# A change to a kernel

A Trainium2 kernel in raw Bass. Each change is traced through the code before it is run; then its result is given, and at the end why.

## The inputs

From the reference program:

~~~python
D_MODEL = 1024
BATCH = 1
SEQ = 1024
DEPTH = 1
DEC_BATCH = 1
DEC_SEQ = 32
PAST_LEN = 1024
CHUNK = 64
LEFT_CHUNKS = 8
BAND_PAST = LEFT_CHUNKS * CHUNK
BAND = BAND_PAST + CHUNK
D_ATTN = D_MODEL // 2
HEAD_DIM = 64
N_HEADS = D_ATTN // HEAD_DIM
REL_CLIP = 128
N_REL = 2 * REL_CLIP + 1
D_POOL = D_MODEL // 2
POOL_WINDOWS = (2, 4, 8, 16)
N_POOL_GRP = len(POOL_WINDOWS)
POOL_GRP = D_POOL // N_POOL_GRP
POOL_PAD = max(POOL_WINDOWS) - 1
N_BRANCH = 2
IN_COLS = D_POOL + 3 * D_ATTN + N_BRANCH * D_MODEL
D_FF = 2816
CONV_W = 3
PLE_DIM = 256
EPS = 1e-6
NEG_INF = -1e30
kernel_name = "hybrid_pool_chunkattn_streaming_encoder_step"
_drawn_inputs = setup_inputs
def setup_inputs(seed: int = 0) -> dict:
    key = jax.random.key(seed)
    ks = jax.random.split(key, 32)
    def nrm(k, shape, scale=1.0):
        return jax.random.normal(k, shape, jnp.float32) * scale
    n_cache_att = min(BAND_PAST, PAST_LEN)
    return {
        "x_prompt": nrm(ks[0], (BATCH, SEQ, D_MODEL)),
        "x_sample": nrm(ks[1], (DEC_BATCH, DEC_SEQ, D_MODEL)),
        "cache_pool": nrm(ks[2], (DEPTH, DEC_BATCH, POOL_PAD, D_POOL)),
        "cache_k": nrm(ks[3], (DEPTH, DEC_BATCH, n_cache_att, N_HEADS, HEAD_DIM)),
        "cache_v": nrm(ks[4], (DEPTH, DEC_BATCH, n_cache_att, N_HEADS, HEAD_DIM)),
        "cache_ffn_conv": nrm(ks[5], (DEPTH, DEC_BATCH, CONV_W - 1, D_FF)),
        "p_prompt": nrm(ks[6], (DEPTH, BATCH, SEQ, PLE_DIM)),
        "p_sample": nrm(ks[7], (DEPTH, DEC_BATCH, DEC_SEQ, PLE_DIM)),
        "g_mix": 1.0 + nrm(ks[8], (DEPTH, D_MODEL), 0.02),
        "w_in": nrm(ks[9], (DEPTH, D_MODEL, IN_COLS), D_MODEL ** -0.5),
        "b_gate": nrm(ks[10], (DEPTH, N_BRANCH * D_MODEL), 0.02),
        "w_pool_grp": nrm(ks[11], (DEPTH, N_POOL_GRP, POOL_GRP, POOL_GRP), POOL_GRP ** -0.5),
        "pool_scale": 1.0 + nrm(ks[12], (DEPTH, D_POOL), 0.02),
        "rel_bias": nrm(ks[13], (DEPTH, N_HEADS, N_REL), 0.5),
        "w_pool_proj": nrm(ks[14], (DEPTH, D_POOL, D_MODEL), D_POOL ** -0.5),
        "w_attn_proj": nrm(ks[15], (DEPTH, D_ATTN, D_MODEL), D_ATTN ** -0.5),
        "w_out": nrm(ks[16], (DEPTH, D_MODEL, D_MODEL), D_MODEL ** -0.5),
        "g_ffn": 1.0 + nrm(ks[17], (DEPTH, D_MODEL), 0.02),
        "w_up": nrm(ks[18], (DEPTH, D_MODEL, 2 * D_FF), D_MODEL ** -0.5),
        "w_dw": nrm(ks[19], (DEPTH, CONV_W, D_FF), CONV_W ** -0.5),
        "b_dw": nrm(ks[20], (DEPTH, D_FF), 0.02),
        "w_down": nrm(ks[21], (DEPTH, D_FF, D_MODEL), D_FF ** -0.5),
        "g_ple": 1.0 + nrm(ks[22], (DEPTH, D_MODEL), 0.02),
        "w_ple": nrm(ks[23], (DEPTH, PLE_DIM, D_MODEL), PLE_DIM ** -0.5),
        "w_ple_gate": nrm(ks[24], (DEPTH, D_MODEL, D_MODEL), D_MODEL ** -0.5),
        "g_final": 1.0 + nrm(ks[25], (D_MODEL,), 0.02),
    }
def setup_inputs(seed=0):
    import zlib
    import numpy as np
    out = dict(_drawn_inputs(seed))
    spreads = {}
    factors = {'g_mix': 2.901,
     'b_gate': 8.0,
     'pool_scale': 6.29,
     'g_ffn': 7.713,
     'b_dw': 16.109,
     'g_ple': 200.0,
     'g_final': 21.464,
     'cache_k': 6.64,
     'cache_v': 5.557,
     'p_prompt': 3.446,
     'p_sample': 3.397,
     'w_ple': 3.37,
     'w_ple_gate': 4.854}
    for name, (base, spread) in spreads.items():
        noise = np.random.default_rng([zlib.crc32(name.encode()), seed]).standard_normal(out[name].shape)
        drawn = base * np.exp(spread * noise) if base else spread * noise
        out[name] = __import__('jax').numpy.asarray(drawn.astype(out[name].dtype))
    for name, factor in factors.items():
        out[name] = (out[name] * factor).astype(out[name].dtype)
    return out
~~~

## The kernel

This version passes the check below. Parts that the changes do not touch are left out, as marked.

~~~python
from contextlib import ExitStack
import numpy as np
import concourse.bass as bass
from concourse import mybir
ALU = mybir.AluOpType
ACT = mybir.ActivationFunctionType
F32 = mybir.dt.float32
F32R = mybir.dt.float32r
P = 128
D_MODEL = 1024
SEQ = 1024
NEW = 32
# ... lines 13 to 31 left out
FT = FF // P
# ... lines 33 to 43 left out
S_OUT = S_GATE + 3 * KT
S_FFN = S_OUT + KT
S_PLE = S_FFN
S_PGATE = S_PLE + 2
STREAM = S_PGATE + KT
FFN_TILES = 6 * GROUPS
TILES = STREAM + FFN_TILES
U_ORDER = (3, 2, 1, 0)
GATE_TILES = ("G0p G0a G1p G1a G2p G2a G3p G3a G4p P0 P1 P2 G4a P3 G5p G5a P4 G6p G6a P5 G7p G7a P6 P7").split()
GATE_STEPS = ("G2p D0 G2a D1 G3p D2 G3a D3 G4p P0 P1 P2 G4a P3 G5p G5a P4 G6p G6a P5 G7p G7a P6 P7").split()
FILL = 4
S_JOB = S_GATE + FILL
J_FIRST = 1
def gate_jobs():
    jobs, n = {}, J_FIRST
    for step in GATE_STEPS:
        jobs[step] = n
        n += 2 if step[0] == "P" else 1
    return jobs, n
JOB, J_OUT = gate_jobs()
def gate_tile(name):
    return S_GATE + GATE_TILES.index(name)
OUT_ORDER = (0, 4, 1, 5, 2, 6, 3, 7)
HT = T // 2
HW = HT // 2
HK = KT // 2
PRODUCTS = 7
ROLES = {"U": "XVXWXVX", "H": "XVXVXWX"}
OPERANDS = {"U": (0, 1, 2, 5, 4, 6, 3), "H": (0, 1, 2, 6, 4, 5, 3)}
COPY_OF = {"U": {2: 1, 4: 3, 5: 2}, "H": {2: 1, 3: 2, 4: 3}}
PIECE_HALF = {"U": (1, None, None, 2, 0, 1, 3), "H": (1, None, None, 1, 0, 2, 3)}
PIECE_SUM = {"U": {1: 1, 2: 3, 4: 2, 5: 4}, "H": {1: 1, 2: 3, 3: 4, 4: 2}}
FREES = {"U": (2, 0, 1, 3), "H": (1, 0, 2, 3), "D": (2, 0, 1, 3), "Z": (2, 0, 1, 3)}
HALVES = FREES["D"]
PIECES_DOWN = 4
UNITS = CH * KT
Z_PIECES = (("D", 0), ("D", 1), ("E", 0), ("D", 2), ("E", 1), ("D", 3), ("E", 2), ("E", 3))
FRAMES = [("U", 0), ("U", 1)]
for _g in range(1, GROUPS - 1):
    FRAMES += [("U", 2 * _g), ("D", _g - 1), ("U", 2 * _g + 1)]
FRAMES += [("U", FT - 2), ("U", FT - 1), ("D", GROUPS - 2), ("Z", GROUPS - 1)]
FRAMES += [("H", FT + _r) for _r in range(KT // 2)]
MIXED = []
for _kind in "DDDDDDEDEEDDEDEEDDEEEEEE":
    _first = sum(_k == _kind for _k, _u in MIXED)
    MIXED += [(_kind, _first), (_kind, _first + 1)]
def counts(*parts):
    return {name: n + 1 for n, name in enumerate(sum(parts, []))}
def rows(name):
    return [name + str(i) for i in range(HK)]
def cycle(*names):
    return [n + str(i) for i in range(HK) for n in names]
GATE_OPERAND = {"B11": 0, "T1": 1, "T2": 2, "T4": 3, "T3": 4, "B21": 5, "B22": 6}
FFN_SUMS = counts(cycle("T1", "T3", "T2", "T4"))
FFN_HIGH = counts(cycle("T1", "B11", "T2", "T3", "T4")[:17], rows("B21"), ["T23", "T33"], rows("B22"), ["T43"])
FFN_LOW = counts(cycle("T1", "B11", "T2", "T3", "T4")[:17], ["T23"], rows("B21"), ["T33"], rows("B22"), ["T43"])
GATE_SUMS = counts(("T10 T11 T13 T12 T30 T31 T20 T21 T41 T40 T32 T33 T22 T23 "
                "T42 T43").split())
GATE_HIGH = counts(("B111 T10 B110 B112 B113 T11 T12 T30 T20 T41 T13 B210 T21 B211 "
                "B213 T40 T22 T32 T23 B212 B222 T43 T33 B221 B220 T42 B223 T31").split())
GATE_LOW = counts(("T10 B111 B110 B112 B113 T11 T12 T41 T30 T20 T13 T40 B222 T22 "
                "B211 B212 T21 B220 B210 T23 T31 T42 B223 B221 T33 T43 T32 B213").split())
class Frame:
    def __init__(self, kind, n, piece, event, read, before):
        self.kind, self.n, self.piece, self.event, self.read, self.before = kind, n, piece, event, read, before
        self.pieces, self.events, self.reads, self.loads = {
            "U": (PRODUCTS, PRODUCTS, 4, 1), "H": (PRODUCTS, PRODUCTS, 4, 1),
            "D": (PIECES_DOWN, UNITS, UNITS, 1), "Z": (2 * PIECES_DOWN, 2 * UNITS, UNITS // 2, 2)}[kind]
        self.x = (3 if n % 2 == 0 else 0) if kind in "UH" else before.x
        self.load = before.load + before.loads if before is not None else 0
# ... lines 114 to 119 left out
def frames_of_ffn():
    out, piece, event, read = [], 0, 0, 0
    for kind, n in FRAMES:
        f = Frame(kind, n, piece, event, read, out[-1] if out else None)
        out.append(f)
        piece, event, read = piece + f.pieces, event + f.events, read + f.reads
    return out, piece, event, read
FRAME, PIECES, EVENTS, READS = frames_of_ffn()
UP = {f.n: f for f in FRAME if f.kind in "UH"}
DOWN = {f.n: f for f in FRAME if f.kind in "DZ"}
LAST = DOWN[GROUPS - 1]
def piece_event(q):
    for fr in FRAME:
        if q < fr.piece + fr.pieces:
            i = q - fr.piece
            if fr.kind == "Z":
                return fr.event + MIXED.index((Z_PIECES[i][0], 6 * Z_PIECES[i][1] + 5)) + 1
# ... lines 137 to 139 left out
def free_product(fr, i):
# ... lines 141 to 143 left out
    if fr.before is None or not fr.opens(i):
# ... lines 145 to 147 left out
    if fr.before.kind == "H":
# ... lines 149 to 156 left out
ORDER = ("aR", "bR", "aL", "bL")
# ... lines 158 to 162 left out
def sums_upto(r, name):
    n = 4 * r + ORDER.index(name) + 1
    return sum(summed(k // 4, ORDER[k % 4]) for k in range(n))
# ... lines 166 to 177 left out
def tile_at(s):
    if s >= S_FFN:
        return s + FFN_TILES
    if s >= S_OUT:
        return S_OUT + OUT_ORDER[s - S_OUT]
    if s >= S_GATE:
        name = GATE_TILES[s - S_GATE]
        return S_GATE + 3 * int(name[1]) + {"Gp": 0, "Ga": 1, "P": 2}[name[0] + name[2:]]
    if 3 <= s < 3 + PAIRS:
        return 4 * U_ORDER[s - 3] + 3
    if s >= 3:
        s -= PAIRS
    return 4 * (s // 3) + (2, 1, 0)[s % 3]
# ... lines 191 to 214 left out
def slot_turns():
# ... lines 216 to 222 left out
    for m in range(SLOTS):
# ... lines 224 to 226 left out
        if m % OTILES in VT_SLOTS and m // OTILES + 1 < PAIRS:
            turn(("V", m // OTILES + 1, VT_SLOTS.index(m % OTILES)), TURN_BANKS[0], "dve")
    return turns
TURN = slot_turns()
def build(nc, xT, pT, w_stream, w_group, relr, g_cols, bias_cols, pool_cols, dw_cols, ckT, cv, cpoolT, cconvT,
          o_y, o_pool_p, o_pool_s, o_k, o_v, o_conv):
    ctx = ExitStack()
    with ctx:
# ... lines 235 to 237 left out
        TB = T * 4
# ... lines 239 to 281 left out
        for k in range(PRODUCTS):
            b = RB + 4 * k * TB if k < 5 else R0 + 4 * (k - 5) * TB
            op_hi.append(at(f"op_hi{k}", [HK, HT], F32R, b))
            op_lo.append(at(f"op_lo{k}", [HK, HT], F32R, b + 2 * TB))
            op_sums.append(at(f"op_sum{k}", [HK, HT], F32, b + 2 * TB))
# ... lines 287 to 297 left out
        ple = at("ple", [KT, T], F32, R0 + 8 * TB)
# ... lines 299 to 329 left out
        wg_raw = at("wg_raw", [PAIRS * P], F32, RB + 4 * TB)
        wg_hi = at("wg_hi", [PAIRS * P], F32R, RB + 4 * TB + PAIRS * P * 4)
        wg_lo = at("wg_lo", [PAIRS * P], F32R, RB + 4 * TB + 2 * PAIRS * P * 4)
        assert 4 * TB + 3 * PAIRS * P * 4 <= PAIR_BYTES
        gate_ring = [at(f"gate{k}", [T], F32, RU + k * TB) for k in range(4)]
        u_row = at("u_row", [PAIRS, UW], F32, RU)
        def gate_of(j):
            if j < 2:
                return merged[:, 2 * j, :], merged[:, 2 * j + 1, :]
            if j == 2:
                return merged[:, 6, :], merged[:, 7, :]
            return gate_ring[2 * (1 - j % 2)][:], gate_ring[2 * (1 - j % 2) + 1][:]
        ps = ctx.enter_context(nc.psum_tensor("ps", [P, 8 * 512], F32))
        squares = [rms[:], tmp[:, 0:T], acc[:]]
        def job_set(n):
            return ps[:, (n % 2) * 1536:(n % 2) * 1536 + 1536].rearrange("p (c n) -> p c n", c=CH)[:, :, 0:CW]
        def by_chunk(ap):
            return ap.rearrange("p (c n) -> p c n", c=CH)
        def bank(n, width=512):
            return ps[:, n * 512:n * 512 + width]
        ps_s = [ps[:, 2 * 512:2 * 512 + BAND], ps[:, 4 * 512:4 * 512 + BAND]]
        def ps_turn(n):
            return bank(n.bank) if n.bank != 7 else ps[:, 7 * 512 + P:8 * 512]
        ps_o = bank(7, P)
        def region(fr, i, c):
            return bank(2 * fr.region(i) + c, HW)
        def product_out(fr, i):
            r = fr.region(i)
# ... lines 358 to 363 stand in the diff
            return w_lo[q // 2 % 2][:, q % 2 * HK * P:(q % 2 + 1) * HK * P]
        def piece_total(q):
            return w_sum[q // 2 % 2][:, q % 2 * HK * P:(q % 2 + 1) * HK * P]
        def second_total(fr):
            return spare_half[:, 0:HK * P] if fr.kind == "U" else piece_total(fr.piece + 2)
        stage_h = {"aL": tmp[:, 0:HT], "aR": tmp[:, HT:T], "bR": spare_half[:]}
        def two_banks(n):
            return ps[:, n * 1024:(n + 1) * 1024].rearrange("p (c n) -> p c n", c=2)[:, :, 0:HW]
        def quarter(r, name):
            half = slice(0, HT) if name[1] == "L" else slice(HT, T)
            x = UP[FT + r].x
            place = two_banks({"aR": 2, "aL": 1, "bL": x, "bR": 3 - x}[name])
            return 2 * r + (name[0] == "b"), half, place
        def scaled_row(i):
            return ple[:, 6 + i, :] if i < 2 else p_raw[:, i - 2, :]
        def square_of(n):
            return rms[:] if n // KT == 2 and n % 2 == 1 or n == 2 * KT - 1 else tmp[:, 0:T]
        def mid_slot(f):
            return 3 if f == FT - 1 else f % 3
        ps_norm = [bank(6, CW), bank(7, CW), bank(6, CW)]
        def sem(name):
            return ctx.enter_context(nc.semaphore(name))
        w_loaded = [sem("w_loaded0"), sem("w_loaded1")]
        w_hi_done = sem("w_hi_done")
        w_split = sem("w_split")
        tile_done = sem("tile_done")
        part_done = sem("part_done")
# ... lines 391 to 436 left out
        half_loaded = [sem(f"half_loaded{h}") for h in range(4)]
        piece_sum = sem("piece_sum")
        piece_hi_done = sem("piece_hi_done")
        piece_split = sem("piece_split")
# ... lines 441 to 463 left out
        h_mul = sem("h_mul")
# ... lines 465 to 475 left out
        def _(sp):
            def load_tile(s, k, first=False):
                if not first:
                    sp.wait_ge(w_split, s - 1)
                sp.dma_start(w_raw[k][:], w_stream[tile_at(s)]).then_inc(w_loaded[k], 16)
            def load_pair(j):
                if j >= 2:
                    sp.wait_ge(s_read, 2 * OTILES * (j - 1))
                    sp.wait_ge(pv_done, OTILES * (j - 1))
                sp.dma_start(ck_sb[j % 2][:], ckT[j]).then_inc(pair_loaded[j % 2], 16)
                sp.dma_start(cv_sb[j % 2][:], cv[j]).then_inc(pair_loaded[j % 2], 16)
                sp.dma_start(bias_sb[j % 2][:], bass.AP(line_dram.tensor, 2 * j * P * LINE + P - 1,
                                                           [[LINE - 1, P], [P * LINE, 2], [1, BAND]])).then_inc(pair_loaded[j % 2], 16)
            def store_kv(j):
                sp.wait_ge(chunk_read, pair_chunks(j) - CH)
                sp.dma_start(o_v[j], vT[j % 2][:, SEQ - PAST:T]).then_inc(kv_stored, 16)
                sp.dma_start(o_k[j], kT[j % 2][:, SEQ - PAST:T]).then_inc(kv_stored, 16)
            sp.dma_start(g_sb[:], g_cols).then_inc(consts_loaded, 16)
            sp.dma_start(x_in[:, 0, :], xT[0]).then_inc(x_loaded[0], 16)
            load_tile(0, 0, first=True)
            sp.dma_start(line[0:2 * PAIRS, LINE - N_REL:LINE], relr).then_inc(line_loaded, 16)
            for k in range(1, KT):
                sp.dma_start(x_in[:, k, :], xT[k]).then_inc(x_loaded[k], 16)
                if k == 3:
                    load_tile(1, 1, first=True)
            sp.wait_ge(line_made, 1)
            sp.dma_start(line_row, line[0:2 * PAIRS, :]).then_inc(line_stored, 16)
            load_tile(2, 0)
            load_tile(3, 1)
            sp.wait_ge(line_stored, 16)
            sp.dma_start(line_dram, line_row[:, None, :].broadcast_to([2 * PAIRS, P, LINE])).then_inc(line_spread, 16)
            for dst, src in ((gate_b[:], bias_cols), (pool_sc[:], pool_cols), (dw[:], dw_cols),
                             (conv_hist[:], cconvT)):
                sp.dma_start(dst, src).then_inc(consts_loaded, 16)
            for g in range(PAIRS):
                sp.dma_start(u_row[:, g, SAMPLE_U - HIST:SAMPLE_U], cpoolT[g]).then_inc(pool_hist_loaded, 16)
            sp.wait_ge(line_spread, 16)
            load_pair(0)
            for s in range(4, 8):
                load_tile(s, s % 2)
            for j in range(PAIRS):
                store_kv(j)
                if j + 1 < PAIRS:
                    load_pair(j + 1)
                for s in range(3 * j + 8, 3 * j + 11):
                    load_tile(s, s % 2)
            sp.wait_ge(s_read, 2 * OTILES * (PAIRS - 1))
            sp.wait_ge(pv_done, OTILES * (PAIRS - 1))
            sp.dma_start(wg_raw[:], w_group).then_inc(group_loaded, 16)
            for s in range(3 * PAIRS + 8, S_FFN):
                load_tile(s, s % 2)
            sp.wait_ge(w_split, S_FFN)
            def half_free(j, fr):
                sp.wait_ge(piece_split, fr.piece + fr.pieces - PIECES_DOWN + j + 1)
            def half_of(tile, n):
                return w_stream[tile][:, n * HK * P:(n + 1) * HK * P]
            def load_half(h, src):
                sp.dma_start(half_raw(h), src).then_inc(half_loaded[h], 16)
            def mixed_half(i):
# ... lines 535 to 541 stand in the diff
                    if fr.kind == "U":
                        load_half(h, half_of(up_tile(fr.n, n), h // 2))
                    elif fr.kind == "H":
                        load_half(h, half_of(tile_at(S_PGATE + 2 * (fr.n - FT) + n), h // 2))
                    elif fr.kind == "D":
                        load_half(h, half_of(down_tile(fr.n, i // 2), i % 2))
                    else:
                        load_half(h, mixed_half(i))
                if fr.kind == "Z":
                    for i, h in enumerate(HALVES):
                        sp.wait_ge(piece_split, fr.piece + i + 1)
                        load_half(h, mixed_half(4 + i))
                if fr is DOWN[GROUPS - 2]:
                    sp.wait_ge(ffn_done, UP[FT - 1].event + PRODUCTS)
                    sp.dma_start(p_raw[:], pT).then_inc(p_loaded, 16)
            for k in range(POOL_RIGHT):
                sp.wait_ge(y_pool, k + 1)
                sp.dma_start(o_y[k][:, HT:T], x_res[:, k, HT:T]).then_inc(stored, 16)
            for k in range(POOL_LEFT):
                sp.wait_ge(y_pool, POOL_RIGHT + k + 1)
                sp.dma_start(o_y[k][:, 0:HT], x_res[:, k, 0:HT]).then_inc(stored, 16)
        n_consts = 4 + sum(WINDOWS)
        @block.gpsimd
        def _(pool):
            def split(s, i, k, free, count):
                pool.wait_ge(w_loaded[k], 16 * i + 16)
                pool.wait_ge(free, count)
                pool.tensor_tensor(w_hi[k][:], w_raw[k][:], zero[:].broadcast_to([P, KT * P]), ALU.add).then_inc(w_hi_done, 1)
                pool.wait_ge(w_hi_done, s + 1)
                pool.tensor_tensor(w_lo[k][:], w_raw[k][:], w_hi[k][:].bitcast(F32), ALU.subtract).then_inc(w_split, 1)
            pool.memset(ones[:], 1.0).then_inc(consts_made, 1)
            pool.memset(ident[:], 0.0).then_inc(consts_made, 1)
            pool.wait_ge(consts_made, 2)
            pool.affine_select(out=ident[:], in_=ident[:], compare_op=ALU.not_equal, fill=1.0, base=0,
                               pattern=[[-1, P]], channel_multiplier=1).then_inc(consts_made, 1)
            pool.memset(zero[:], 0.0).then_inc(consts_made, 1)
            for g, w in enumerate(WINDOWS):
                for c in range(w - 1):
                    pool.memset(inv_cnt[:, g, c:c + 1], 1.0 / (c + 1)).then_inc(consts_made, 1)
                pool.memset(inv_cnt[:, g, w - 1:PAD], 1.0 / w).then_inc(consts_made, 1)
            pool.wait_ge(consts_made, n_consts)
            pool.wait_ge(w_split, 2)
            pool.wait_ge(acc_done, KT - 1)
            for s in range(2, S_JOB + 2):
                split(s, s // 2, s % 2, chunk_done, CH * (s - 1))
            with pool.Fori(S_JOB // 2 + 1, S_FFN // 2) as i:
                for k in range(2):
                    split(2 * i + k, i, k, tile_done, 2 * i + k - 1 - S_JOB)
            def slot_free(q):
                if q < 4:
                    pool.wait_ge(tile_done, S_FFN - 1 + q // 2 - S_JOB)
                else:
                    pool.wait_ge(ffn_done, piece_event(q - 4))
            def piece_low(q, x):
                pool.wait_ge(piece_hi_done, q + 1)
                pool.tensor_tensor(piece_lo(q), x, piece_hi(q).bitcast(F32), ALU.subtract).then_inc(piece_split, 1)
            def half_in(h, fr, again=0):
# ... lines 599 to 605 stand in the diff
                half_in(3, fr)
                slot_free(q + 1)
                pool.tensor_tensor(total1, a21, a22, ALU.add).then_inc(piece_sum, 1)
# ... lines 609 to 627 stand in the diff
                elif fr.kind == "D":
                    for i, h in enumerate(HALVES):
                        piece_low(fr.piece + i, half_raw(h))
                else:
                    for i in range(fr.pieces):
                        piece_low(fr.piece + i, half_raw(HALVES[i % 4]))
            pool.wait_ge(row_scaled, POOL_LEFT)
            pool.wait_ge(rms_kept, 1)
            for k in range(POOL_RIGHT):
                pool.tensor_tensor(x_res[:, k, HT:T], x_res[:, k, HT:T], rms[:, HT:T], ALU.mult).then_inc(y_pool, 1)
            pool.wait_ge(rms_kept, 2)
            for k in range(POOL_LEFT):
                pool.tensor_tensor(x_res[:, k, 0:HT], x_res[:, k, 0:HT], rms[:, 0:HT], ALU.mult).then_inc(y_pool, 1)
        @block.tensor
        def _(pe):
            def three(out, w_h, w_l, x_h, x_l, first, last):
                for n, (w, x) in enumerate(((w_h, x_h), (w_h, x_l), (w_l, x_h))):
                    for c in range(CH):
                        mm = pe.matmul(out[:, c, :], w, x[:, c * CW:(c + 1) * CW],
                                       start=first and n == 0, stop=last and n == 2)
                return mm
            def chunk_part(s, d, b0, b1):
                c = d % CH
                out = bank(bank_of(d), CW)
                k = s % 2
                for b in range(b0, b1):
                    col = slice(b * P, (b + 1) * P)
# ... lines 655 to 659 left out
            def product(job, k, x_h, x_l, x0=0, w0=0, n=KT, ready=None):
                if job[0] > J_FIRST:
                    pe.wait_ge(evacuated, job[1])
                for b in range(n):
                    if ready is not None:
# ... lines 665 to 692 left out
            def bank_ready(n):
                if n.previous is not None:
# ... lines 695 to 757 left out
            def values(m):
# ... lines 759 to 767 left out
                for b in range(nb):
# ... lines 769 to 771 left out
                    for h in range(2):
# ... lines 773 to 776 left out
                        elif b < PAST // P:
# ... lines 778 to 787 left out
            for m in range(SLOTS):
# ... lines 789 to 800 left out
                if t in VT_SLOTS and j < PAIRS:
                    pe.wait_ge(chunk_read, pair_chunks(j) - 2 * CH)
                    turn_value(j, VT_SLOTS.index(t))
# ... lines 804 to 823 left out
            for step in GATE_STEPS:
                if step[0] == "D":
                    pooled(int(step[1]))
                elif step[0] == "G":
# ... lines 828 to 834 left out
            def lows(table, first, name):
                return [first + table[name + str(b)] for b in range(HK)]
            def up(f, i, ready=None):
                fr = UP[f]
                q = fr.piece + i
                w_h, w_l = piece_hi(q), piece_lo(q)
                pe.wait_ge(piece_split, q + 1)
# ... lines 842 to 845 left out
                if fr.before is LAST and fr.opens(i):
                    banks = [LAST.unit_bank(s) // 2 for s in range(len(MIXED) - 8, len(MIXED))]
                    s = len(MIXED) - 8 + banks.index(fr.region(i))
# ... lines 849 to 852 left out
                if fr.kind == "H" and f > FT and i == 0:
                    pe.wait_ge(h_added, 4 * (f - FT) - 2)
                if fr.kind == "H" and f > FT and i in (1, 5):
                    pe.wait_ge(h_acc, sums_upto(f - FT - 1, "aR" if i == 1 else "aL"))
                if fr.kind == "H" and f > FT and i == 5:
# ... lines 858 to 861 left out
                for b in range(HK):
                    if ready is not None:
                        pe.wait_ge(op_split, ready[b])
                    col = slice(b * P, (b + 1) * P)
                    for n, (w, part) in enumerate(((w_h, op_hi), (w_h, op_lo), (w_l, op_hi))):
                        for c in range(2):
                            mm = pe.matmul(region(fr, i, c), w[:, col], part[x][:, b, c * HW:(c + 1) * HW],
                                           start=opens and b == 0 and n == 0, stop=b == HK - 1 and n == 2,
# ... lines 870 to 874 left out
            def down(g):
                fr = DOWN[g]
                pe.wait_ge(mid_split, 2 * g + 2)
                for u in range(UNITS):
                    m, c = u // CH, u % CH
                    q = fr.piece + m // 2
                    if u % (2 * CH) == 0:
                        pe.wait_ge(piece_split, q + 1)
# ... lines 883 to 891 left out
            def mixed():
# ... lines 893 to 895 left out
                for s, (kind, u) in enumerate(MIXED):
                    q = fr.piece + Z_PIECES.index((kind, u // 6))
                    if u % 6 == 0:
                        pe.wait_ge(piece_split, q + 1)
                    if s < 8:
                        pe.wait_ge(ffn_read, fr.read + s - 7)
                    elif MIXED[s - 8][0] == "D":
# ... lines 903 to 929 left out
            for fr in FRAME[1:]:
                if fr.kind == "D":
                    down(fr.n)
                elif fr.kind == "Z":
                    mixed()
                elif fr.n == FT:
# ... lines 936 to 963 left out
            last_norm(HT, right, ple[:, KT - 2, :], False, False)
            last_norm(HT, right, ple[:, KT - 1, :], False, True).then_inc(norm_done, 1)
            pe.wait_ge(h_sq, 2 * KT - 1)
            last_norm(0, left, ple[:, KT - 2, :], False, False)
            pe.wait_ge(h_sq, 2 * KT)
            last_norm(0, left, ple[:, KT - 1, :], False, True).then_inc(norm_done, 1)
        @block.scalar
        def _(act):
# ... lines 972 to 1005 left out
            for g in U_ORDER:
                i = U_ORDER.index(g)
# ... lines 1008 to 1087 left out
                pooled_hi(g)
                if g + 1 < PAIRS:
                    difference_hi(g + 1)
            for j in range(4, KT):
                sigmoid(j, 0)
                sigmoid(j, 1)
            act.wait_ge(tile_done, gate_tile("G7a") + 1 - S_JOB)
            for k in range(KT):
                if k == KT - 1:
                    act.wait_ge(tile_done, gate_tile("P7") + 1 - S_JOB)
                    for m in range(KT):
                        act.dma_start(x_res[:, m, :], xT[m]).then_inc(x_again[m], 16)
                act.wait_ge(merged_ready, k + 1)
                act.activation(m_hi[:, k, :], merged[:, k, :], ACT.Copy).then_inc(m_hi_done, 1)
            act.wait_ge(m_split, KT)
            issued = [0]
            def pieces_upto(count):
                while issued[0] < min(count, PIECES):
                    q = issued[0]
                    fr = next(fr for fr in FRAME if q < fr.piece + fr.pieces)
                    i = q - fr.piece
                    h = PIECE_HALF[fr.kind][i] if fr.kind in "UH" else HALVES[i % 4]
                    if fr.kind in "UH" and i in PIECE_SUM[fr.kind]:
                        act.wait_ge(piece_sum, up_sums(fr) + PIECE_SUM[fr.kind][i])
                    else:
                        act.wait_ge(half_loaded[h], 16 * (fr.load + (i // 4 if fr.kind == "Z" else 0)) + 16)
                    if h is not None or fr.kind == "U" and i == 2:
                        if q < 4:
# ... lines 1116 to 1122 stand in the diff
                if which is None:
                    act.wait_ge(op_sum, count)
                    act.activation(op_hi[k][:, i, :], op_sums[k][:, i, :], ACT.Copy).then_inc(op_hi_done, 1)
                else:
                    act.activation(op_hi[k][:, i, :], x, ACT.Copy, scale=g_col(gain, which)).then_inc(op_hi_done, 1)
            def halves(ap):
                return ap.rearrange("p (c n) -> p c n", c=2)
            rest = SEQ - HT - HW
            a_right = [a_row[:, 2 + HT:2 + HT + HW], a_row[:, 2 + HT + HW:2 + SEQ], a_row[:, SAMPLE_A:AW]]
            def copy_p1(f):
                act.wait_ge(ffn_done, UP[f].event + 1)
                if f >= 2:
                    act.wait_ge(mid_split, f - 1)
                act.activation(halves(b_row[f % 2][:, 0:HT]), product_out(UP[f], 0), ACT.Copy).then_inc(ffn_copied, 1)
            def copy_p5(f):
                act.wait_ge(ffn_done, UP[f].event + 2)
                act.activation(halves(b_row[f % 2][:, HT:T]), product_out(UP[f], 1), ACT.Copy).then_inc(ffn_copied, 1)
            def copy_u2(f):
                act.wait_ge(ffn_done, UP[f].event + 3)
                if f > 0:
                    act.wait_ge(conv_done, f)
                    act.wait_ge(conv_kept, f)
                else:
                    act.wait_ge(acc_done, 2 * (KT - 1) - 1)
                u2 = product_out(UP[f], 2)
                act.activation(a_right[0], u2[:, 0, :], ACT.Copy)
                act.activation(a_right[1], u2[:, 1, 0:rest], ACT.Copy)
                act.activation(a_right[2], u2[:, 1, rest:HW], ACT.Copy).then_inc(ffn_copied, 1)
# ... lines 1151 to 1154 left out
            for n, k in enumerate(OUT_ORDER):
# ... lines 1156 to 1165 left out
                else:
                    if n == KT - 1:
                        for j in range(HK):
                            if j == 2:
                                copy_p1(0)
                            op_high(5, j, x_res[:, HK + j, 0:HT], HK + j, 0)
# ... lines 1172 to 1181 left out
            act.wait_ge(op_sum, FFN_SUMS[f"T2{HK - 1}"])
            square(x_res[:, OUT_ORDER[KT - 1], :], KT + KT - 1)
            pieces_upto(6)
            op_high(6, 0, x_res[:, HK, HT:T], HK, 0)
            op_high(6, 1, x_res[:, HK + 1, HT:T], HK + 1, 0)
            copy_u2(0)
            op_high(6, 2, x_res[:, HK + 2, HT:T], HK + 2, 0)
            op_high(6, 3, x_res[:, HK + 3, HT:T], HK + 3, 0)
            pieces_upto(7)
            op_high(3, HK - 1, None, None, FFN_SUMS[f"T4{HK - 1}"])
# ... lines 1192 to 1209 left out
            def ffn_mid_hi(f):
                act.wait_ge(mid_ready, f + 1)
                if f == FT - 1:
                    act.wait_ge(ffn_done, UP[f].event + PRODUCTS)
                elif f >= 3:
# ... lines 1215 to 1217 left out
            for fr in FRAME[1:FRAME.index(LAST)]:
                pieces_upto(fr.piece + 4)
                if fr.kind == "U":
                    if pending is not None:
                        ffn_conv0(pending)
                    copy_p1(fr.n)
                    pieces_upto(fr.piece + 5)
                    copy_p5(fr.n)
                    pieces_upto(fr.piece + 6)
                    if pending is not None:
                        ffn_gelu(pending)
                    copy_u2(fr.n)
                    pieces_upto(fr.piece + 7)
                    if pending is not None:
                        ffn_mid_hi(pending)
                    pending = fr.n
                else:
                    if pending is not None:
                        ffn_conv0(pending)
                        pieces_upto(fr.piece + 5)
# ... lines 1238 to 1244 left out
                pieces_upto(fr.piece + fr.pieces + 3)
# ... lines 1246 to 1248 left out
            def ple_out(k):
                s = MIXED.index(("E", 2 * k))
                b = LAST.unit_bank(s)
                row = ple[:].rearrange("p k t -> p (k t)")[:, k * 2 * CW:(k + 1) * 2 * CW]
# ... lines 1253 to 1264 left out
            def high(name, i):
# ... lines 1266 to 1269 left out
                elif name[0] == "B":
                    act.wait_ge(ffn_read, tile_read(HK + i))
                    act.wait_ge(ffn_done, LAST.event + (len(MIXED) if name == "B22" else MIXED.index(("D", UNITS - 1)) + 1))
                    op_high(k, i, x_res[:, HK + i, HT:T] if name == "B22" else x_res[:, HK + i, 0:HT], HK + i, 0, gain=2)
                else:
                    op_high(k, i, None, None, summed2 + GATE_SUMS[name + str(i)])
            gate0, gate1 = UP[FT].piece, UP[FT + 1].piece
            pieces_upto(LAST.piece + 4)
# ... lines 1278 to 1282 left out
            pieces_upto(LAST.piece + 5)
# ... lines 1284 to 1288 left out
            pieces_upto(LAST.piece + 6)
# ... lines 1290 to 1298 left out
            pieces_upto(LAST.piece + 7)
            ple_out(1)
            ple_out(2)
            pieces_upto(LAST.piece + 8)
# ... lines 1303 to 1335 left out
            def copy_h(r, name, i):
                fr = UP[FT + r]
                act.wait_ge(ffn_done, fr.event + i + 1)
                if r > 0:
                    act.wait_ge(ffn_read, fr.before.read + ORDER.index(name) + 1)
                elif name == "bR":
# ... lines 1342 to 1345 left out
            def sigmoid_h(r, name):
                place = quarter(r, name)[2]
                if name == "bL":
                    act.wait_ge(ffn_read, UP[FT + r].read + 4)
                else:
                    act.wait_ge(h_scaled, 3 * r + ORDER.index(name) + 1)
                act.activation(place, place, ACT.Sigmoid).then_inc(h_open, 1)
            def square_h(r, name):
                k, half, place = quarter(r, name)
                act.wait_ge(h_added, 4 * r + ORDER.index(name) + 1)
# ... lines 1356 to 1359 left out
                elif name == "bR" or r == KT // 2 - 1:
                    act.activation(halves(ple[:, k, half]), x, ACT.Square).then_inc(h_sq, 1)
                else:
                    act.activation(place, x, ACT.Square).then_inc(h_sq, 1)
            copy_h(0, "aL", 0)
# ... lines 1365 to 1384 left out
            sigmoid_h(0, "aL")
            copy_h(1, "aL", 0)
# ... lines 1387 to 1393 left out
            square_h(0, "aL")
# ... lines 1395 to 1401 left out
            for r in range(1, KT // 2):
                q = UP[FT + r].piece
                if r > 1:
                    pieces_upto(q + 4)
                    square_h(r - 1, "bR")
                    copy_h(r, "aL", 0)
                    sigmoid_h(r - 1, "bL")
                    square_h(r - 1, "aL")
# ... lines 1410 to 1423 left out
                sigmoid_h(r, "aL")
# ... lines 1425 to 1433 left out
            square_h(r, "aL")
# ... lines 1435 to 1449 left out
        def _(dve):
            def g_col(which, k):
                return g_sb[:, which * KT + k:which * KT + k + 1]
            def input_lo(dst_hi, dst_lo, x, which, k, n):
                dve.wait_ge(hi_done, n + 1)
                dve.scalar_tensor_tensor(out=dst_lo[:, k, :], in0=x[:, k, :], scalar=g_col(which, k),
                                         in1=dst_hi[:, k, :].bitcast(F32), op0=ALU.mult, op1=ALU.subtract
# ... lines 1457 to 1468 left out
            def first_w_lo(k):
                dve.wait_ge(w_hi_done, k + 1)
                dve.tensor_tensor(w_lo[k][:], w_raw[k][:], w_hi[k][:].bitcast(F32), ALU.subtract).then_inc(w_split, 1)
# ... lines 1472 to 1490 left out
            def chunk_out(dst, d, factor=None):
                cols = slice(d % CH * CW, (d % CH + 1) * CW)
                dve.wait_ge(chunk_done, d + 1)
                if factor is None:
# ... lines 1495 to 1520 left out
            def average(g, i, chain):
# ... lines 1522 to 1537 left out
                dve.tensor_tensor(u[:, PAD:2 * PAD], part[:, 0:PAD], u[:, PAD:2 * PAD], ALU.subtract)
                for lo, hi in ((2 * PAD, PAD + SEQ), (SAMPLE_U, UW)):
                    ins = dve.scalar_tensor_tensor(out=u[:, lo:hi], in0=win[:, lo:hi], scalar=1.0 / w,
                                                   in1=u[:, lo:hi], op0=ALU.mult, op1=ALU.subtract)
# ... lines 1542 to 1603 left out
            def output_lo(m):
# ... lines 1605 to 1607 left out
                dve.tensor_tensor(at_lo[:, j, t * P:t * P + rows], ps_o[:, 0:rows],
                                  at_hi[:, j, t * P:t * P + rows].bitcast(F32), ALU.subtract).then_inc(o_read, 1)
            def slot_chunk(d):
# ... lines 1611 to 1615 left out
                else:
# ... lines 1617 to 1621 left out
                    elif kind == 1:
# ... lines 1623 to 1625 left out
            for m in range(SLOTS):
# ... lines 1627 to 1642 left out
                if t in VT_SLOTS and j < PAIRS:
                    value_out(j, VT_SLOTS.index(t))
# ... lines 1645 to 1651 left out
            dve.tensor_tensor(wg_lo[:], wg_raw[:], wg_hi[:].bitcast(F32), ALU.subtract).then_inc(group_split, 1)
            def difference_lo(g):
                dve.wait_ge(d_hi_done, g + 1)
                for dst, src in ((slice(0, SEQ), slice(PAD, PAD + SEQ)), (slice(SEQ, T), slice(SAMPLE_U, UW))):
                    ins = dve.tensor_tensor(d_lo[:, dst], u_row[:, g, src], d_hi[:, dst].bitcast(F32), ALU.subtract)
# ... lines 1657 to 1661 left out
            def pooled_lo(g):
                dve.wait_ge(y_hi_done, g + 1)
                dve.scalar_tensor_tensor(out=by_chunk(y_lo[:, g, :]), in0=job_set(JOB[f"D{g}"]),
                                         scalar=pool_sc[:, g:g + 1], in1=by_chunk(y_hi[:, g, :].bitcast(F32)),
                                         op0=ALU.mult, op1=ALU.subtract).then_inc(evacuated, 1)
# ... lines 1667 to 1678 left out
            def merged_lo(k):
                dve.wait_ge(m_hi_done, k + 1)
                dve.tensor_tensor(m_lo[:, k, :], merged[:, k, :], m_hi[:, k, :].bitcast(F32), ALU.subtract
# ... lines 1682 to 1711 left out
            def op_add(k, i, out, x, which, y, op, gain=1):
                if which is None:
# ... lines 1714 to 1717 left out
            def op_low(k, i, high, x=None, which=None, gain=1):
                dve.wait_ge(op_hi_done, high)
                hi = op_hi[k][:, i, :].bitcast(F32)
                if which is None:
                    dve.tensor_tensor(op_lo[k][:, i, :], op_sums[k][:, i, :], hi, ALU.subtract).then_inc(op_split, 1)
                else:
                    dve.scalar_tensor_tensor(out=op_lo[k][:, i, :], in0=x, scalar=g_col(gain, which), in1=hi,
                                             op0=ALU.mult, op1=ALU.subtract).then_inc(op_split, 1)
            def op_sum_at(k, i):
                return op_sums[k][:, i, :]
            for n, k in enumerate(OUT_ORDER):
# ... lines 1729 to 1734 left out
                if n % 2 == 0:
                    dve.wait_ge(y_made, i + 1)
                    op_add(1, i, op_sum_at(1, i), rms[:, HT:T], None, rms[:, 0:HT], ALU.subtract)
                    op_low(1, i, FFN_HIGH[f"T1{i}"])
                    op_low(0, i, FFN_HIGH[f"B11{i}"], left, k)
                else:
                    op_add(4, i, op_sum_at(4, i), right, k, rms[:, HT:T], ALU.subtract)
# ... lines 1742 to 1744 left out
                    op_add(3, i, op_sum_at(3, i), left, k, op_sum_at(2, i), ALU.subtract)
# ... lines 1746 to 1756 left out
            def up_done(f, i):
                dve.wait_ge(ffn_done, UP[f].event + i + 1)
            def own(f, n):
                dve.wait_ge(ffn_read, UP[f].read + n)
# ... lines 1761 to 1765 left out
            def read_p2(f):
# ... lines 1767 to 1771 left out
                dve.tensor_tensor(a_left, b_part(f, False), product_out(UP[f], 3), ALU.add).then_inc(ffn_read, 1)
            def read_u3(f):
                up_done(f, 4)
                copied(f, 2)
                dve.tensor_tensor(b_part(f, True), b_part(f, True), product_out(UP[f], 4), ALU.add).then_inc(ffn_read, 1)
            def read_p3(f):
                up_done(f, 5)
                copied(f, 3)
                x = product_out(UP[f], 5)
# ... lines 1781 to 1791 left out
            def read_u4(f):
                up_done(f, 6)
                own(f, 3)
                dve.tensor_tensor(b_part(f, False), product_out(UP[f], 6), halves(rms[:, 0:HT]), ALU.mult).then_inc(ffn_read, 1)
# ... lines 1796 to 1810 left out
            def ffn_lo(f):
                dve.wait_ge(mid_ready, f + 1)
                dve.wait_ge(mid_hi_done, f + 1)
                dve.tensor_tensor(mid_lo[mid_slot(f)][:], b_row[f % 2][:], mid_hi[mid_slot(f)][:].bitcast(F32), ALU.subtract
# ... lines 1815 to 1821 left out
            def down_pair(r):
                dve.wait_ge(ffn_done, LAST.event + MIXED.index(("D", 2 * r)) + 2)
                x = x_res[:].rearrange("p k t -> p (k t)")[:, 2 * r * CW:(2 * r + 2) * CW].rearrange("p (c n) -> p c n", c=2)
                b = LAST.unit_bank(MIXED.index(("D", 2 * r)))
# ... lines 1826 to 1832 left out
            for i in range(HK):
                op_low(5, i, FFN_HIGH[f"B21{i}"], x_res[:, HK + i, 0:HT], HK + i)
            op_low(4, HK - 1, FFN_HIGH[f"T3{HK - 1}"])
# ... lines 1836 to 1839 left out
            for i in range(HK):
                op_low(6, i, FFN_HIGH[f"B22{i}"], x_res[:, HK + i, HT:T], HK + i)
            op_low(3, HK - 1, FFN_HIGH[f"T4{HK - 1}"])
# ... lines 1843 to 1850 left out
            def low_p():
                for k in range(2):
                    dve.wait_ge(p_hi_done, k + 1)
                    dve.tensor_tensor(p_lo[:, k, :], p_raw[:, k, :], p_hi[:, k, :].bitcast(F32), ALU.subtract
                                      ).then_inc(p_split, 1)
            def up_frame(f, pending):
                if pending is not None:
# ... lines 1858 to 1866 left out
            def down_frame(g, pending):
                if pending is not None:
                    scale_b(pending)
                    read_u4(pending)
                for u in range(UNITS):
                    down_add(g, u)
                    if pending is not None:
# ... lines 1874 to 1882 left out
            for fr in FRAME[1:FRAME.index(LAST)]:
                if fr.kind == "U":
# ... lines 1885 to 1891 left out
            def gate_sum(name, i):
                k, m, y = GATE_OPERAND[name], HK + i, scaled_row(i)
                if name in ("T1", "T3"):
                    dve.wait_ge(y_made, HK + y_order.index(i) + 1)
                if name in ("T3", "T4"):
                    dve.wait_ge(ffn_read, tile_read(m))
                if name == "T1":
                    op_add(k, i, op_sum_at(k, i), y[:, HT:T], None, y[:, 0:HT], ALU.subtract)
                elif name == "T3":
                    op_add(k, i, op_sum_at(k, i), x_res[:, m, HT:T], m, y[:, HT:T], ALU.subtract, 2)
                elif name == "T2":
                    dve.wait_ge(op_sum, summed2 + GATE_SUMS[f"T3{i}"])
                    op_add(k, i, op_sum_at(k, i), op_sum_at(4, i), None, y[:, 0:HT], ALU.add)
                else:
                    dve.wait_ge(op_sum, summed2 + GATE_SUMS[f"T2{i}"])
                    op_add(k, i, op_sum_at(k, i), x_res[:, m, 0:HT], m, op_sum_at(2, i), ALU.subtract, 2)
            def gate_low(name, i):
# ... lines 1909 to 1911 left out
                elif name == "B11":
                    op_low(k, i, n, x_res[:, i, 0:HT], i, 2)
                elif name == "B22":
                    op_low(k, i, n, x_res[:, HK + i, HT:T], HK + i, 2)
                else:
                    dve.wait_ge(op_sum, summed2 + max(GATE_SUMS[t + str(j)] for t in ("T1", "T2", "T3") for j in (2, 3)))
                    op_low(k, i, n, x_res[:, HK + i, 0:HT], HK + i, 2)
            def read_h(r, name):
                k, half, place = quarter(r, name)
                fr = UP[FT + r]
# ... lines 1922 to 1925 left out
                i, c = {"aR": (3, 3), "bR": (4, 2), "aL": (5, 1)}[name]
# ... lines 1927 to 1931 left out
            def scale_h(r, name):
                k, half, place = quarter(r, name)
                own(FT + r, ORDER.index(name) + 1)
                dve.tensor_tensor(place, place, halves(rms[:, half]), ALU.mult).then_inc(h_scaled, 1)
            def mul_h(r, name):
                k, half, place = quarter(r, name)
                n = 4 * r + ORDER.index(name) + 1
                dve.wait_ge(h_open, n)
                dve.tensor_tensor(place, place, halves(ple[:, k, half]), ALU.mult).then_inc(h_mul, 1)
            def add_h(r, name):
                k, half, place = quarter(r, name)
                dve.wait_ge(h_mul, 4 * r + ORDER.index(name) + 1)
                x = halves(x_res[:, k, half])
                dve.tensor_tensor(x, place, x, ALU.add).then_inc(h_added, 1)
            def acc_h(r, name):
                k, half, place = quarter(r, name)
                if summed(r, name):
                    n = sums_upto(r, name)
                    dve.wait_ge(h_sq, 4 * r + ORDER.index(name) + 1)
                    if n > 1:
                        dve.wait_ge(h_acc, n - 1)
                    sq = halves(ple[:, k, half]) if name == "bR" or r == KT // 2 - 1 else place
# ... lines 1954 to 2030 left out
            read_h(0, "aL")
            scale_h(0, "aL")
            read_h(0, "bL")
            mul_h(0, "aL")
            acc_h(0, "bR")
            add_h(0, "aL")
# ... lines 2037 to 2039 left out
            for r in range(1, KT // 2):
# ... lines 2041 to 2049 left out
                read_h(r, "aL")
                scale_h(r, "aL")
                acc_h(r, "bR")
                if r < KT // 2 - 1:
                    mul_h(r, "aL")
                    add_h(r, "aL")
                    read_h(r, "bL")
                    acc_h(r, "aL")
                else:
                    read_h(r, "bL")
                    mul_h(r, "aL")
                    add_h(r, "aL")
# ... lines 2062 to 2157 left out
~~~

## The check

Each version is built for the chip and then run in the instruction-level simulator with its race detector on. The run must end, and the outputs must be finite and agree with the reference within bounds. A version can fail by a data race, a semaphore race, a deadlock, NaN or inf, wrong values, a read of memory that it has not written, or a refusal by the build. The simulator fills memory that was never written with NaN and refuses most reads of bytes that still belong to an earlier tile.

## Change 1, to the kernel above

~~~diff
--- before.py
+++ after.py
@@ -358,6 +358,12 @@
             return ps[:, r * 1024:r * 1024 + 1024].rearrange("p (c n) -> p c n", c=2)[:, :, 0:HW]
         def half_raw(h):
             return w_raw[(1, 0, 0, 1)[h]][:, (0, 0, 1, 1)[h] * HK * P:((0, 0, 1, 1)[h] + 1) * HK * P]
+        def raw_of(h, fr):
+            if h == 3 and far_a22(fr):
+                return ple[:, 2 * (fr.n - FT) - 4, 0:HK * P]
+            return half_raw(h)
+        def far_a22(fr):
+            return fr.kind == "H" and fr.n - FT > 1
         def piece_hi(q):
             return w_hi[q // 2 % 2][:, q % 2 * HK * P:(q % 2 + 1) * HK * P]
         def piece_lo(q):
@@ -535,7 +541,12 @@
                 kind, j = Z_PIECES[i]
                 return half_of(down_tile(GROUPS - 1, j // 2) if kind == "D" else tile_at(S_PLE + j // 2), j % 2)
             for fr in FRAME:
+                if far_a22(fr):
+                    sp.wait_ge(h_mul, 4 * (fr.n - FT - 2) + ORDER.index("aL") + 1)
+                    sp.dma_start(raw_of(3, fr), half_of(tile_at(S_PGATE + 2 * (fr.n - FT) + 1), 1)).then_inc(half_loaded[3], 16)
                 for i, h in enumerate(FREES[fr.before.kind] if fr.before is not None else HALVES):
+                    if h == 3 and far_a22(fr):
+                        continue
                     if fr.before is not None:
                         half_free(i, fr.before)
                     n = (1, 0, 0, 1)[h]
@@ -599,7 +610,7 @@
                 pool.wait_ge(half_loaded[h], 16 * (fr.load + again) + 16)
             def up_pieces(fr):
                 q, sums = fr.piece, up_sums(fr)
-                a21, a11, a12, a22 = (half_raw(h) for h in range(4))
+                a21, a11, a12, a22 = (raw_of(h, fr) for h in range(4))
                 total1, total2 = piece_total(q + 1), second_total(fr)
                 piece_low(q, a11)
                 half_in(0, fr)
@@ -609,19 +620,29 @@
                 pool.wait_ge(piece_sum, sums + 1)
                 pool.tensor_tensor(a21, a11, a21, ALU.subtract).then_inc(piece_sum, 1)
                 if fr.kind == "H":
+                    piece_low(q + 1, total1)
                     slot_free(q + 2)
-                elif fr.n > 0:
-                    pool.wait_ge(piece_split, UP[fr.n - 1].piece + 3)
-                pool.tensor_tensor(total2, total1, a11, ALU.subtract).then_inc(piece_sum, 1)
-                pool.wait_ge(piece_sum, sums + 3)
-                piece_low(q + 1, total1)
-                half_in(2, fr)
-                pool.wait_ge(piece_split, q + 1)
-                pool.tensor_tensor(a11, a12, total2, ALU.subtract).then_inc(piece_sum, 1)
-                pool.wait_ge(piece_sum, sums + 4)
-                piece_low(q + 2, total2)
+                    pool.wait_ge(piece_sum, sums + 2)
+                    pool.tensor_tensor(total2, a22, a21, ALU.subtract).then_inc(piece_sum, 1)
+                    half_in(2, fr)
+                    pool.wait_ge(piece_split, q + 1)
+                    pool.wait_ge(piece_sum, sums + 3)
+                    piece_low(q + 2, total2)
+                    pool.tensor_tensor(a11, a12, total2, ALU.subtract).then_inc(piece_sum, 1)
+                    pool.wait_ge(piece_sum, sums + 4)
+                else:
+                    if fr.n > 0:
+                        pool.wait_ge(piece_split, UP[fr.n - 1].piece + 3)
+                    pool.tensor_tensor(total2, total1, a11, ALU.subtract).then_inc(piece_sum, 1)
+                    pool.wait_ge(piece_sum, sums + 3)
+                    piece_low(q + 1, total1)
+                    half_in(2, fr)
+                    pool.wait_ge(piece_split, q + 1)
+                    pool.tensor_tensor(a11, a12, total2, ALU.subtract).then_inc(piece_sum, 1)
+                    pool.wait_ge(piece_sum, sums + 4)
+                    piece_low(q + 2, total2)
                 for i in range(3, PRODUCTS):
-                    piece_low(q + i, half_raw(PIECE_HALF[fr.kind][i]))
+                    piece_low(q + i, raw_of(PIECE_HALF[fr.kind][i], fr))
             for fr in FRAME:
                 if fr.kind in "UH":
                     up_pieces(fr)
@@ -1116,7 +1137,7 @@
                             act.wait_ge(tile_done, S_FFN - 1 + q // 2 - S_JOB)
                         else:
                             act.wait_ge(ffn_done, piece_event(q - 4))
-                    x = half_raw(h) if h is not None else second_total(fr) if i == 2 else piece_total(q)
+                    x = raw_of(h, fr) if h is not None else second_total(fr) if i == 2 else piece_total(q)
                     act.activation(piece_hi(q), x, ACT.Copy).then_inc(piece_hi_done, 1)
                     issued[0] += 1
             def op_high(k, i, x, which, count, gain=1):
~~~

### Trace

1. The hunks, in order.
   - Helpers: `far_a22(fr)` holds for H frames with r = fr.n - FT > 1, so r = 2 and 3. `raw_of(3, fr)` is then `ple[:, 2r-4, 0:HK*P]`, row 0 or row 2. Everywhere else it is `half_raw(h)`.
   - SP: for r = 2, 3 a wait on `h_mul`, one DMA into that row with `half_loaded[3]` += 16, and a `continue` for h = 3.
   - GpSimd: a22 comes from `raw_of`. The H branch moves `piece_low(q + 1)` ahead of sum 3, computes `total2` as `a22 - a21`, and moves `piece_low(q + 2)` ahead of sum 4. The U branch keeps its old order.
   - The last GpSimd loop and the ACT `pieces_upto` read through `raw_of`.

2. Algebra of sum 3. Sum 1 is total1 = a21 + a22, and sum 2 turns a21 into a11 - a21. The new line gives a22 - (a11 - a21) = a21 + a22 - a11, which equals the old total1 - a11. Only fp32 rounding differs. `PIECE_SUM["H"]` = {1:1, 2:3, 3:4, 4:2} still matches: total1 is sum 1, total2 sum 3, the new a11 sum 4, the new a21 sum 2.

3. Waits inside the H branch. Could a different Q7 core or a late write give stale data? `pool.wait_ge(piece_sum, sums + 2)` stands before the read of the new a21. `half_in(3, fr)` came before sum 1, so a22 is present. total2 is written after `slot_free(q + 2)` and read after `sums + 3`. Sum 4 overwrites a11, whose readers are ACT's hi of q, `piece_low(q)` and sum 2. The wait on `piece_split` at q+1 covers the first two, since that split waited for the hi, and `sums + 2` covers the third. The `sums + 4` wait precedes the split of piece 3, which reads a11. Hazards closed.

4. Can the new order lock GpSimd and ACT? `piece_low(q + 1)` waits for `piece_hi_done` q+2. ACT makes that after `piece_sum` sums+1, already issued. ACT's piece 2 then waits for sums+3, which needs only `slot_free(q + 2)`, i.e. the product of piece q-2 in the previous frame. The old code had that same wait earlier. `piece_low(q + 2)` needs hi q+3, which needs sum 3, issued before it. ACT's piece 3 needs sum 4, issued after that split, and the split does not need piece 3. No cycle.
   Writes to `piece_lo(q+1)` are still behind `slot_free(q + 1)`, and those to `piece_lo(q+2)` behind `slot_free(q + 2)`.

5. Size and content of the new place. HK*P = 4*128 = 512 fp32, and T = 1024 + 32 = 1056, so HT = 528. Columns 0:512 lie in the left half of a row. A half tile is [128, 512], so shapes agree, and an SBUF row is legal for DMA, GpSimd and ACT. `op_hi[6]` with its low part takes R0+4TB to R0+8TB, so `ple` at R0+8TB does not meet it.

6. Is row 0 still wanted when the r = 2 load starts? The reader is `mul_h(0, "aL")`, with k = 0 and the left half. The wait is h_mul >= 4*0 + 2 + 1 = 3, the count `add_h(0, "aL")` itself uses. For r = 3, row 2 left belongs to `mul_h(1, "aL")`, and the wait is 4*1 + 2 + 1 = 7. The earlier writer, `ple_out`, stands on ACT before the sigmoid that `mul_h` waits for.
   Later printed writes into `ple` by `square_h` are the right half of odd rows (bR) and all of rows 6 and 7 (r = 3). `last_norm` reads rows 6 and 7. Neither touches row 0 or 2 left. One branch of `square_h` and the final scaling are left out.

7. SP order and deadlock. H2's load waits for h_mul 3, i.e. quarter aL of H0. On ACT `sigmoid_h(0, "aL")` stands before `copy_h(1, "aL", 0)`, and the H2 pieces first appear in print at `pieces_upto(q + 4)` of trip r = 2. H1's loads were all issued before SP reaches this wait. H3's load waits for h_mul 7, after H2's four loads are issued. Apart from the wait on h_mul 3 for the one into `ple`, those need only splits of H1 through its piece 5. SP has no other duty that these waits delay except later loads.

8. Semaphore reuse: does dropping `half_free(3, ...)` let H3's increments on `half_loaded[3]` mix with H2's? The Trainium skill's DMA page warns that two DMAs in flight on one semaphore can meet a wait early. The wait in question is `half_in(3, H2)`. On DVE, trip r = 1 prints `scale_h(r, "aL")`, then `acc_h(r, "bR")`, then `mul_h(r, "aL")`. `acc_h(1, "bR")` waits for h_sq >= 6, so for `square_h(1, "bR")`. ACT issues that in trip r = 2, after `pieces_upto(q + 4)`. Piece 1 of H2 there waits for sum 1, which GpSimd issued after `half_in(3, H2)`. So h_mul 7 follows that wait, provided `summed(1, "bR")` holds; its body is left out.
   This chain also rechecks step 7 for a cycle: h_mul 7 now needs H2's pieces 0 to 3, whose loads precede the H3 wait. It closes.

9. The same question for H2 against H1. h_mul 3 follows `sigmoid_h(0, "aL")`. `copy_h(1, "aL", 0)` is the very next ACT line and needs product 0 of H1, so at least H1's first piece copy stands in the left-out lines before the sigmoid. Later trips take four pieces at that point. With four, piece 1 waits for sum 1 and so for `half_in(3, H1)`. The exact count is not printed.
   ACT's own direct wait on `half_loaded[3]` is for piece 6. If H2's DMA adds to the count by then, H1's data had already landed by the GpSimd wait, so the value is only larger.

10. The remaining indices. `continue` keeps the enumeration, so h = 1, 0, 2 still wait for i = 0, 1, 2 with `FREES["H"]`. Splits 3, 4, 5 of H are a11, a21, a12, in the unchanged order. Row 0 receives one DMA and row 2 one, so no reuse arises within `ple`. Count per frame stays 16, matching `fr.load` with loads = 1. The source is `tile_at(S_PGATE + 2r + 1)`, half 1, the same as `half_of(..., h // 2)` with n = 1.
    ACT's `x = raw_of(h, fr)` falls back for D, Z and U, where `far_a22` is false.

11. Weighing. The algebra, the in-frame waits, the shapes and the row lifetimes close on printed lines. The riskiest new access is H3's DMA into row 2 with its increment on `half_loaded[3]`. It is held by `sp.wait_ge(h_mul, ...)` at 7, backed by the DVE order `acc_h(r, "bR")` before `mul_h(r, "aL")`. What remains is the left-out ACT lines for H1 and the body of `summed`, where a semaphore race would be the first failure. The forecast is a pass.

Verdict before the run: it passes the check (chance of passing: 83 in 100).

### Result

The version read memory that it had not written, or went out of bounds.

~~~text
RuntimeError: Attempt to read data for sbuf tensor w_sum0_56 (id: 13) accessed memory that's potentially conflicting with
  - w_lo0_54 (line 243, 
~~~

## Trying a fix

The message says that a read of `w_sum0` met bytes now held by `w_lo0`; it is cut after `w_lo0`'s line 243. `piece_total(q)` and `piece_lo(q)` take the same slot and half, and their tensors likely share bytes, as `op_sums` and `op_lo` do. In an H frame `total2` is `piece_total(q + 2)`. For the first H frame q = 22*7 + 10*4 + 8 = 202, and 204 // 2 % 2 = 0, so it lies in `w_sum0`. The change put `piece_low(q + 2, total2)` before sum 4, so `w_lo0` replaces `total2` before `a12 - total2` reads it. Sum 4 must come first, with its wait, as before. The early `piece_low(q + 1, total1)` is sound, because the new sum 3 no longer reads `total1`; U's `total2` is in `spare_half`.

~~~diff
--- before.py
+++ after.py
@@ -628,7 +628,7 @@
                     pool.wait_ge(piece_split, q + 1)
                     pool.wait_ge(piece_sum, sums + 3)
-                    piece_low(q + 2, total2)
                     pool.tensor_tensor(a11, a12, total2, ALU.subtract).then_inc(piece_sum, 1)
                     pool.wait_ge(piece_sum, sums + 4)
+                    piece_low(q + 2, total2)
                 else:
                     if fr.n > 0:
~~~

Sum 4 now reads `total2` while it is whole, and the wait at `sums + 4` ends that read before `w_lo0` is written. Counts keep their order, and sum 4 needs only the split of piece q, half 2 and sum 3, issued before it, so no cycle appears. The remaining risk is a second fault behind the first: the early load into `ple`, or H2's increment on `half_loaded[3]`, rests partly on left-out lines. A pass is more likely than not. Chance of passing: 77 in 100.

The patched version passed the check.

The run confirms that moving sum 4 and its `sums + 4` wait ahead of the split of piece 2 cures the fault; the patched version was not run on a chip. It gives up only the early `piece_low(q + 2, total2)`; the early split of piece 1, sum 3 as `a22 - a21` and the loads into `ple` stay. That `w_sum` lies on `w_lo` rests on left-out lines and the message. No other printed place needs mending.

## Why change 1 failed

The deciding rule, that a total laid under its own low part is dead once its split is issued, comes from the message and the code. Before the change, the H branch kept it: `total1 - a11` stood before `piece_low(q + 1, total1)`, and sum 4 with its wait on `sums + 4` before `piece_low(q + 2, total2)`. A chip would be harmed too: sum 4 would subtract total2's small low part, or a mixture, instead of total2 (not run).

The trace in hindsight. Step 3 went wrong. It listed who reads a11 before sum 4 overwrites it, but for total2 said only that it is "written after `slot_free(q + 2)` and read after `sums + 3`", then "Hazards closed". It did not ask whether `piece_low(q + 2, total2)` leaves total2 intact. Step 4 checked that this moved line cannot lock and that its slot is free of the earlier product, but never that its write takes total2's bytes.

The printed code hinted at the overlay. `piece_total` and `piece_lo` slice alike. `slot_free(q + 1)` and, for H only, `slot_free(q + 2)` guard the writing of the totals, while U's total2 in `spare_half` has no such guard. `op_sums` and `op_lo` share `b + 2 * TB` in the same style. In the first kernel each total's last other reader precedes its split.

Step 11 then repeated that the in-frame waits close, which was false for total2, and ranked the DMA into row 2 as riskiest. The failure came in code that every H frame runs, whatever `far_a22` gives. The patched version kept the loads into `ple` with their waits and passed, so steps 6 to 9 met no failure there.

To carry over. When a split into high and low parts is moved ahead of another reader of its source, check whether the low part is written over that source; a slot-free wait in front of the source's own write is a sign that it is.
